# A change to a kernel

A Trainium2 kernel in Tile for eight cores. Each change is traced through the code before it is run; then its result is given, and at the end why.

## The inputs

From the reference program:

~~~python
D_MODEL = 2048
BATCH = 1
SEQ = 256
DEPTH = 1
N_MIXERS = 3
N_HEADS = 16
HEAD_DIM = D_MODEL // N_HEADS
D_FF = 4 * D_MODEL
CONV_WIDTH = 31
MOBA_BLOCK = 256
MOBA_TOPK = 3
MOBA_Q_CHUNK = 16
FOX_Q_BLOCK = 128
NORM_EPS = 1e-6
NEG_INF = -1e30
LAYER_MIXERS = tuple(i % N_MIXERS for i in range(DEPTH))
N_CONV = LAYER_MIXERS.count(0)
N_MOBA = LAYER_MIXERS.count(1)
N_FOX = LAYER_MIXERS.count(2)
kernel_name = 'hybrid_conv_moba_fox_decoder'
_drawn_inputs = setup_float32
def setup_float32(seed: int = 0) -> dict:
    key = jax.random.key(0)
    ks = iter(jax.random.split(key, 32))
    d = D_MODEL
    sd = d ** -0.5
    return {
        'x': _normal(next(ks), (BATCH, SEQ, d), 1.0),
        'c': _normal(next(ks), (BATCH, d), 1.0),
        'norm1_g': 1.0 + _normal(next(ks), (DEPTH, d), 0.02),
        'norm2_g': 1.0 + _normal(next(ks), (DEPTH, d), 0.02),
        'mod_w': _normal(next(ks), (DEPTH, d, 6 * d), 0.5 * sd),
        'mod_b': _normal(next(ks), (DEPTH, 6 * d), 0.02),
        'mlp_w1': _normal(next(ks), (DEPTH, d, D_FF), sd),
        'mlp_w2': _normal(next(ks), (DEPTH, D_FF, d), D_FF ** -0.5),
        'conv_w_in': _normal(next(ks), (N_CONV, d, 2 * d), sd),
        'conv_b_in': _normal(next(ks), (N_CONV, 2 * d), 0.02),
        'conv_dw_w': _normal(next(ks), (N_CONV, CONV_WIDTH, d), CONV_WIDTH ** -0.5),
        'conv_dw_b': _normal(next(ks), (N_CONV, d), 0.02),
        'conv_ln_g': 1.0 + _normal(next(ks), (N_CONV, d), 0.02),
        'conv_ln_b': _normal(next(ks), (N_CONV, d), 0.02),
        'conv_w_out': _normal(next(ks), (N_CONV, d, d), sd),
        'conv_b_out': _normal(next(ks), (N_CONV, d), 0.02),
        'moba_w_qkv': _normal(next(ks), (N_MOBA, d, 3 * d), sd),
        'moba_q_g': 1.0 + _normal(next(ks), (N_MOBA, HEAD_DIM), 0.02),
        'moba_k_g': 1.0 + _normal(next(ks), (N_MOBA, HEAD_DIM), 0.02),
        'moba_w_o': _normal(next(ks), (N_MOBA, d, d), sd),
        'fox_w_in': _normal(next(ks), (N_FOX, d, 4 * d + N_HEADS), sd),
        'fox_b_f': 2.0 + _normal(next(ks), (N_FOX, N_HEADS), 0.5),
        'fox_q_g': 1.0 + _normal(next(ks), (N_FOX, HEAD_DIM), 0.02),
        'fox_k_g': 1.0 + _normal(next(ks), (N_FOX, HEAD_DIM), 0.02),
        'fox_w_o': _normal(next(ks), (N_FOX, d, d), sd),
    }
def setup_float32(seed=0):
    import zlib
    import numpy as np
    out = dict(_drawn_inputs(seed))
    spreads = {}
    factors = {'norm1_g': 4.607,
     'norm2_g': 3.335,
     'conv_b_in': 4.783,
     'conv_ln_g': 4.246,
     'conv_ln_b': 4.767,
     'conv_b_out': 2.942,
     'conv_dw_b': 7.004}
    for name, (base, spread) in spreads.items():
        noise = np.random.default_rng([zlib.crc32(name.encode()), seed]).standard_normal(out[name].shape)
        drawn = base * np.exp(spread * noise) if base else spread * noise
        out[name] = jnp.asarray(drawn.astype(out[name].dtype))
    for name, factor in factors.items():
        out[name] = (out[name] * factor).astype(out[name].dtype)
    return out
def setup_inputs():
    return {k: jnp.asarray(v).astype(jnp.bfloat16) for k, v in setup_float32(0).items()}
~~~

## The kernel

This version passes the check below.

~~~python
from concourse import mybir
import concourse.bass as bass
from concourse.masks import make_identity
BF = mybir.dt.bfloat16
F32 = mybir.dt.float32
AF = mybir.ActivationFunctionType
OP = mybir.AluOpType
AX = mybir.AxisListType
GROUPS = [list(range(8))]
ALL = ("core_a", "core_b", "hbm")
TAPS = 31
EPS = 1e-6
R_DW, R_MODB, R_BIN, R_N1, R_N2, R_DWB, R_LNG, R_LNB, R_BOUT, NROWS = 0, 31, 37, 39, 40, 41, 42, 43, 44, 45
def input_shard_spec():
    return {
        "x": (None, None, ALL),
        "norm1_g": (None, ALL),
        "norm2_g": (None, ALL),
        "conv_dw_w": (None, None, ALL),
        "conv_dw_b": (None, ALL),
        "conv_ln_g": (None, ALL),
        "conv_ln_b": (None, ALL),
        "conv_b_out": (None, ALL),
        "conv_w_out": (None, None, ALL),
        "mlp_w1": (None, None, ALL),
        "mlp_w2": (None, ALL, None),
    }
def sync_dep(tc, frm, to, reason):
    tc.add_manual_dep(
        frm.ins, to.ins.name,
        mybir.DependencyInfo(mybir.DependencyClass.Sync, mybir.DependencyReason.DATA),
        reason=reason,
    )
def kernel(tc, ins, outs):
    nc = tc.nc
    V, A, T, P, S = nc.vector, nc.scalar, nc.tensor, nc.gpsimd, nc.sync
    out = outs[0]
    with (
        tc.sbuf_pool(name="wts", bufs=1) as wp,
        tc.sbuf_pool(name="act", bufs=1) as ap,
        tc.sbuf_pool(name="tmp", bufs=2) as tp,
        tc.psum_pool(name="acc", bufs=6) as accp,
        tc.psum_pool(name="misc", bufs=2) as mp,
    ):
        def acc(name):
            return accp.tile([128, 512], F32, tag="acc", name=name)
        def misc(name, dt=F32, cols=512):
            return mp.tile([128, cols], dt, tag="misc", name=name)
        pid = S.partition_id()
        pida = A.partition_id()
        x_own = ap.tile([128, 2, 256], BF, name="x_own")
        c_row = ap.tile([16, 128], BF, name="c_row")
        crow = ap.tile([64, 256], BF, name="crow")
        modA = wp.tile([128, 16, 512], BF, tag="modab", name="modA")
        modG1 = wp.tile([128, 16, 256], BF, name="modG1")
        modG2 = wp.tile([128, 16, 256], BF, name="modG2")
        w_in = wp.tile([128, 16, 2, 256], BF, tag="w16", name="w_in")
        w_out = wp.tile([128, 16, 256], BF, name="w_out")
        w1 = wp.tile([128, 16, 1024], BF, name="w1")
        S.dma_start(out=x_own[:], in_=ins["x"][0].rearrange("(b p) d -> p b d", p=128))
        S.dma_start(out=c_row[:], in_=ins["c"][0].rearrange("(k p) -> k p", p=128))
        mw = ins["mod_w"][0].rearrange("(k p) n -> p k n", p=128)
        def load_mod(dst, chunk, k0, k1):
            return S.dma_start(out=dst[:, k0:k1, :], in_=mw[:, k0:k1, bass.ds(pid * 256 + 2048 * chunk, 256)])
        for q in range(2):
            for h, ch in ((0, 0), (1, 1)):
                load_mod(modA[:, :, 256 * h:256 * h + 256], ch, 8 * q, 8 * q + 8)
        A.dma_start(out=crow[R_DW:R_DW + 31, :], in_=ins["conv_dw_w"][0])
        A.dma_start(out=crow[R_MODB:R_MODB + 6, :],
                    in_=ins["mod_b"][0].rearrange("(j d) -> j d", j=6)[:, bass.ds(pida * 256, 256)])
        A.dma_start(out=crow[R_BIN:R_BIN + 2, :],
                    in_=ins["conv_b_in"][0].rearrange("(j d) -> j d", j=2)[:, bass.ds(pida * 256, 256)])
        for r, n in ((R_N1, "norm1_g"), (R_N2, "norm2_g"), (R_DWB, "conv_dw_b"),
                     (R_LNG, "conv_ln_g"), (R_LNB, "conv_ln_b"), (R_BOUT, "conv_b_out")):
            A.dma_start(out=crow[r:r + 1, :], in_=ins[n][:, :])
        wi = ins["conv_w_in"][0].rearrange("(k p) (h n) -> p k h n", p=128, h=2)
        def load_win(q):
            for h in range(2):
                yield S.dma_start(out=w_in[:, 4 * q:4 * q + 4, h, :],
                                  in_=wi[:, 4 * q:4 * q + 4, h, bass.ds(pid * 256, 256)])
        win_loads = [d for q in range(4) for d in load_win(q)]
        wo = ins["conv_w_out"][0].rearrange("(k p) n -> p k n", p=128)
        wout_loads = [S.dma_start(out=w_out[:, 8 * q:8 * q + 8, :], in_=wo[:, 8 * q:8 * q + 8, :]) for q in range(2)]
        g1_loads = [load_mod(modG1, 2, 8 * q, 8 * q + 8) for q in range(2)]
        w1r = ins["mlp_w1"][0].rearrange("(k p) n -> p k n", p=128)
        w1v = w1r.rearrange("p (r i) n -> p i r n", i=2)
        w1t = w1.rearrange("p (r i) n -> p i r n", i=2)
        w1_loads = [S.dma_start(out=w1t[:, i, 2 * q:2 * q + 2, :], in_=w1v[:, i, 2 * q:2 * q + 2, :])
                    for i in range(2) for q in range(4)]
        ex = ap.tile([128, 4096], BF, name="ex")
        xT_all = ex.rearrange("p (r j t) -> p r j t", r=8, j=2)
        v_all = ex.rearrange("p (j r t) -> p j r t", r=8, j=2)
        o_all = ex.rearrange("p (q r t) -> p q r t", r=8, q=4)
        sx_all = ap.tile([128, 8, 2], F32, name="sx_all")
        m_all = ap.tile([128, 8, 4], F32, name="m_all")
        ln_all = ap.tile([128, 8, 4], F32, name="ln_all")
        h_all = ap.tile([128, 2, 8, 258], BF, name="h_all")
        s2_all = ap.tile([128, 8, 2], F32, name="s2_all")
        recv = ap.tile([128, 4, 8, 128], BF, name="recv")
        ident = ap.tile([128, 128], BF, name="ident")
        make_identity(nc, ident[:])
        identf = ap.tile([128, 128], F32, name="identf")
        V.tensor_copy(identf[:], ident[:])
        ones_c = ap.tile([128, 1], BF, name="ones_c")
        V.memset(ones_c[:], 1.0)
        ones_f = ap.tile([128, 1], F32, name="ones_f")
        V.memset(ones_f[:], 1.0)
        cpad = ap.tile([128, 16, 32], BF, name="cpad")
        V.memset(cpad[:], 0.0)
        u_pad = ap.tile([128, 2, 288], BF, name="u_pad")
        V.memset(u_pad[:, :, 0:32], 0.0)
        cps = misc("cps", BF, 1024)
        T.transpose(cps[:, 0:16], c_row[:], ident[0:16, 0:16])
        A.activation(cpad[:, :, 0], cps[:, 0:16], AF.Silu)
        xT = ap.tile([128, 2, 256], BF, name="xT")
        xps = misc("xps", BF, 1024)
        for j in range(2):
            for b in range(2):
                T.transpose(xps[:, 256 * j + 128 * b:256 * j + 128 * b + 128],
                            x_own[:, b, 128 * j:128 * j + 128], ident[:])
        V.tensor_copy(xT[:], xps[:, 0:512].rearrange("p (j t) -> p j t", j=2))
        sx = ap.tile([128, 2], F32, name="sx")
        junk = tp.tile([128, 256], F32, tag="junk", name="junk")
        for b in range(2):
            A.activation(junk[:], x_own[:, b, :], AF.Square, accum_out=sx[:, b:b + 1])
        ccol = ap.tile([128, 2, NROWS], F32, name="ccol")
        for j in range(2):
            kps = misc("kps", BF, 1024)
            T.transpose(kps[:, 0:NROWS], crow[0:NROWS, 128 * j:128 * j + 128], ident[0:NROWS, 0:NROWS])
            V.tensor_copy(ccol[:, j, :], kps[:, 0:NROWS])
        def con(row, j=None):
            return ccol[:, :, row] if j is None else ccol[:, j, row:row + 1]
        diag = ap.tile([128, 2, TAPS, 128], BF, name="diag")
        for j in range(2):
            for k in range(TAPS):
                V.tensor_scalar(diag[:, j, k, :], ident[:], con(R_DW + k, j), None, OP.mult)
        with tc.collective(
            replica_groups=GROUPS, sems=17,
            shared_outs=[ex[:], sx_all[:], m_all[:], ln_all[:], h_all[:], s2_all[:], recv[:]],
        ) as cc:
            sems = list(cc.sems)
            def gather(dst, src, pattern="R p f -> S p R f"):
                sem = sems.pop(0)
                n = cc.remote_dma_broadcast_einops(dst, src, remote_sem=sem, repeat=pattern)
                cc.wait_inc(sem, n, acquire=[dst])
            def modvec(w, n, name):
                ps = misc("mv_" + name)
                for k in range(16):
                    g = k % 4
                    T.matmul(ps[32 * g:32 * g + 32, 0:n], lhsT=cpad[:, k, :], rhs=w[:, k, 0:n],
                             start=(k < 4), stop=(k >= 12), tile_position=(0, 32 * g))
                rows = tp.tile([128, 512], F32, tag="mrows", name="mr_" + name)
                A.copy(rows[:, 0:n], ps[:, 0:n])
                cp = misc("mc_" + name)
                for b in range(n // 128):
                    T.matmul(cp[:, b:b + 1], lhsT=rows[:, 128 * b:128 * b + 128], rhs=ones_f[:], start=True, stop=True)
                return cp
            gather(xT_all[:].rearrange("p r j t -> p r (j t)"), xT[:].rearrange("p j t -> p (j t)"))
            gather(sx_all[:], sx[:])
            def rstd_cols(dst, ssum, n):
                t = tp.tile([128, 4], F32, tag="rs", name="rs_t")
                V.tensor_scalar(t[:, 0:n], ssum, 1.0 / 2048, EPS, OP.mult, OP.add)
                A.activation(t[:, 0:n], t[:, 0:n], AF.Sqrt)
                V.reciprocal(dst, t[:, 0:n])
            def row_bcast(ps, col0, col):
                T.transpose(ps[:, col0:col0 + 128], col.to_broadcast([128, 128]), identf[:])
            sxt = ap.tile([128, 2], F32, name="sxt")
            V.tensor_reduce(sxt[:], sx_all[:].rearrange("p r b -> p b r"), AX.X, OP.add)
            r1 = ap.tile([128, 2], F32, name="r1")
            rstd_cols(r1[:], sxt[:], 2)
            rps = misc("rps")
            for b in range(2):
                row_bcast(rps, 128 * b, r1[:, b:b + 1])
            rstd1 = ap.tile([128, 256], F32, name="rstd1")
            V.tensor_copy(rstd1[:], rps[:, 0:256])
            mA = modvec(modA, 512, "a")
            mcol = ap.tile([128, 4], F32, name="mcol")
            V.tensor_tensor(mcol[:, 0:2], mA[:, 0:2], con(R_MODB + 0), OP.add)
            sc1 = tp.tile([128, 2], F32, tag="sc", name="sc1")
            V.tensor_tensor(sc1[:], mA[:, 2:4], con(R_MODB + 1), OP.add)
            V.scalar_tensor_tensor(mcol[:, 2:4], sc1[:], 1.0, con(R_N1), OP.add, OP.mult)
            gather(m_all[:], mcol[:])
            modB = wp.tile([128, 16, 512], BF, tag="modab", name="modB")
            b_loads = [load_mod(modB[:, :, 256 * h:256 * h + 256], 3 + h, 8 * q, 8 * q + 8)
                       for q in range(2) for h in range(2)]
            xg = ap.tile([128, 8, 2, 258], BF, name="xg")
            V.tensor_copy(xg[:, :, :, 256], m_all[:, :, 0:2])
            for r in range(8):
                for j in range(2):
                    V.tensor_scalar(xg[:, r, j, 0:256], xT_all[:, r, j, :], m_all[:, r, 2 + j:3 + j], None, OP.mult)
            u_ps = {}
            for j in range(2):
                for h in range(2):
                    u_ps[h, j] = acc(f"u{h}{j}")
            for k in range(8):
                for j in range(2):
                    for h in range(2):
                        T.matmul(u_ps[h, j][:, 0:257], lhsT=w_in[:, k, h, 128 * j:128 * j + 128],
                                 rhs=xg[:, k // 2, k % 2, 0:257], start=(k == 0), stop=False)
            for j in range(2):
                for h in range(2):
                    for k in range(8, 16):
                        T.matmul(u_ps[h, j][:, 0:257], lhsT=w_in[:, k, h, 128 * j:128 * j + 128],
                                 rhs=xg[:, k // 2, k % 2, 0:257], start=False, stop=(k == 15))
            vf = ap.tile([128, 2, 256], F32, name="vf")
            st_ps = misc("st_ps")
            for j in range(2):
                ba = tp.tile([128, 1], F32, tag="ba", name="ba")
                bg = tp.tile([128, 1], F32, tag="bg", name="bg")
                gz = tp.tile([128, 256], F32, tag="gz", name="gz")
                az = tp.tile([128, 256], F32, tag="az", name="az")
                sg = tp.tile([128, 256], F32, tag="sg", name="sg")
                V.tensor_tensor(gz[:], u_ps[1, j][:, 0:256], rstd1[:], OP.mult)
                V.tensor_tensor(bg[:], u_ps[1, j][:, 256:257], con(R_BIN + 1, j), OP.add)
                A.activation(sg[:], gz[:], AF.Sigmoid, bias=bg[:])
                V.tensor_tensor(az[:], u_ps[0, j][:, 0:256], rstd1[:], OP.mult)
                V.tensor_tensor(ba[:], u_ps[0, j][:, 256:257], con(R_BIN, j), OP.add)
                V.scalar_tensor_tensor(u_pad[:, j, 30:286], az[:], ba[:], sg[:], OP.add, OP.mult)
                cv = acc(f"cv{j}")
                for k in range(TAPS):
                    T.matmul(cv[:, 0:256], lhsT=diag[:, j, k, :], rhs=u_pad[:, j, k:k + 256],
                             start=(k == 0), stop=(k == TAPS - 1))
                v16 = tp.tile([128, 256], BF, tag="v16", name="v16")
                q16 = tp.tile([128, 256], BF, tag="q16", name="q16")
                V.tensor_scalar(v16[:], cv[:, 0:256], con(R_DWB, j), None, OP.add)
                A.activation(q16[:], cv[:, 0:256], AF.Square, bias=con(R_DWB, j))
                A.activation(vf[:, j, :], cv[:, 0:256], AF.Identity, bias=con(R_DWB, j))
                for s, src in enumerate((v16, q16)):
                    for b in range(2):
                        cidx = 4 * j + 2 * s + b
                        T.matmul(st_ps[:, cidx:cidx + 1], lhsT=src[:, 128 * b:128 * b + 128], rhs=ones_c[:],
                                 start=True, stop=True)
            g2_loads = [load_mod(modG2, 5, 8 * q, 8 * q + 8) for q in range(2)]
            w2r = ins["mlp_w2"][0].rearrange("(k p) n -> p k n", p=128)
            w2t = [wp.tile([128, 4, 2048], BF, tag=("w2a", "w16")[q], name=f"w2_{q}") for q in range(2)]
            w2_loads = [S.dma_start(out=w2t[q // 4][:, q % 4, :], in_=w2r[:, q, :]) for q in range(8)]
            st = ap.tile([128, 4], F32, name="st")
            V.tensor_copy(st[:], st_ps[:, 0:4])
            V.tensor_tensor(st[:], st[:], st_ps[:, 4:8], OP.add)
            gather(ln_all[:], st[:])
            lt = ap.tile([128, 4], F32, name="lt")
            V.tensor_reduce(lt[:], ln_all[:].rearrange("p r b -> p b r"), AX.X, OP.add)
            mean = ap.tile([128, 2], F32, name="mean")
            V.tensor_scalar(mean[:], lt[:, 0:2], 1.0 / 2048, None, OP.mult)
            mu2 = ap.tile([128, 2], F32, name="mu2")
            V.tensor_tensor(mu2[:], mean[:], mean[:], OP.mult)
            var = ap.tile([128, 2], F32, name="var")
            V.scalar_tensor_tensor(var[:], lt[:, 2:4], 1.0 / 2048, mu2[:], OP.mult, OP.subtract)
            V.tensor_scalar(var[:], var[:], 0.0, EPS, OP.max, OP.add)
            sd = ap.tile([128, 2], F32, name="sd")
            A.activation(sd[:], var[:], AF.Sqrt)
            rl = ap.tile([128, 2], F32, name="rl")
            V.reciprocal(rl[:], sd[:])
            lps = misc("lps")
            for b in range(2):
                row_bcast(lps, 128 * b, mean[:, b:b + 1])
            for b in range(2):
                row_bcast(lps, 256 + 128 * b, rl[:, b:b + 1])
            vT = ap.tile([128, 2, 256], BF, name="vT")
            for j in range(2):
                z = tp.tile([128, 256], F32, tag="z", name="z")
                V.tensor_tensor(z[:], vf[:, j, :], lps[:, 0:256], OP.subtract)
                V.tensor_tensor(z[:], z[:], lps[:, 256:512], OP.mult)
                A.activation(vT[:, j, :], z[:], AF.Silu, bias=con(R_LNB, j), scale=con(R_LNG, j))
                gather(v_all[:, j], vT[:, j, :])
            mG1 = modvec(modG1, 256, "g1")
            g1p = ap.tile([128, 2], F32, name="g1p")
            V.scalar_tensor_tensor(g1p[:], mG1[:, 0:2], 1.0, con(R_MODB + 2), OP.add, OP.add)
            gb = ap.tile([128, 2], F32, name="gb")
            V.tensor_tensor(gb[:], g1p[:], con(R_BOUT), OP.mult)
            xb = ap.tile([128, 2, 256], F32, name="xb")
            for i in range(2):
                V.tensor_scalar(xb[:, i, :], xT[:, i, :], gb[:, i:i + 1], None, OP.add)
            mB = modvec(modB, 512, "b")
            hs = ap.tile([128, 2, 258], BF, name="hs")
            V.memset(hs[:, :, 257:258], 0.0)
            V.tensor_tensor(hs[:, :, 256], mB[:, 0:2], con(R_MODB + 3), OP.add)
            sc2 = tp.tile([128, 2], F32, tag="sc", name="sc2")
            V.tensor_tensor(sc2[:], mB[:, 2:4], con(R_MODB + 4), OP.add)
            gs2 = ap.tile([128, 2], F32, name="gs2")
            V.scalar_tensor_tensor(gs2[:], sc2[:], 1.0, con(R_N2), OP.add, OP.mult)
            y_ps = [acc(f"y{i}") for i in range(2)]
            def wout_mm(i, j, r):
                T.matmul(y_ps[i][:, 0:256], lhsT=w_out[:, 2 * r + j, 128 * i:128 * i + 128], rhs=v_all[:, j, r, :],
                         start=(j == 0 and r == 0), stop=(j == 1 and r == 7))
            for r in range(8):
                for i in range(2):
                    wout_mm(i, 0, r)
            for i in range(2):
                for r in range(8):
                    wout_mm(i, 1, r)
            x1T = ap.tile([128, 2, 256], F32, name="x1T")
            s2_ps = misc("s2_ps")
            for i in range(2):
                V.scalar_tensor_tensor(x1T[:, i, :], y_ps[i][:, 0:256], g1p[:, i:i + 1], xb[:, i, :], OP.mult, OP.add)
                A.activation(hs[:, i, 0:256], x1T[:, i, :], AF.Copy, scale=gs2[:, i:i + 1])
                gather(h_all[:, i], hs[:, i, :])
                sq = tp.tile([128, 256], BF, tag="sq", name="sq")
                A.activation(sq[:], x1T[:, i, :], AF.Square)
                for b in range(2):
                    T.matmul(s2_ps[:, 2 * i + b:2 * i + b + 1], lhsT=sq[:, 128 * b:128 * b + 128], rhs=ones_c[:],
                             start=True, stop=True)
            s2 = ap.tile([128, 2], F32, name="s2")
            V.tensor_copy(s2[:], s2_ps[:, 0:2])
            V.tensor_tensor(s2[:], s2[:], s2_ps[:, 2:4], OP.add)
            gather(s2_all[:], s2[:])
            s2t = ap.tile([128, 2], F32, name="s2t")
            V.tensor_reduce(s2t[:], s2_all[:].rearrange("p r b -> p b r"), AX.X, OP.add)
            r2 = ap.tile([128, 2], F32, name="r2")
            rstd_cols(r2[:], s2t[:], 2)
            r2ps = misc("r2ps")
            for b in range(2):
                row_bcast(r2ps, 128 * b, r2[:, b:b + 1])
            rstd2 = ap.tile([128, 256], F32, name="rstd2")
            V.tensor_copy(rstd2[:], r2ps[:, 0:256])
            x1t = ap.tile([128, 2, 256], F32, name="x1t")
            for b in range(2):
                xp = misc("xp")
                for i in range(2):
                    T.transpose(xp[:, 128 * i:128 * i + 128], x1T[:, i, 128 * b:128 * b + 128], identf[:])
                V.tensor_copy(x1t[:, b, :], xp[:, 0:256])
            u2 = ap.tile([128, 8, 256], BF, name="u2")
            def w1_mm(ps, f, i, r, start, stop):
                T.matmul(ps[:, 0:257], lhsT=w1[:, 2 * r + i, 128 * f:128 * f + 128], rhs=h_all[:, i, r, 0:257],
                         start=start, stop=stop)
            def w1_post(ps, f):
                b = tp.tile([128, 1], F32, tag="b1", name="b1")
                z = tp.tile([128, 256], F32, tag="z1", name="z1")
                V.tensor_copy(b[:], ps[:, 256:257])
                V.tensor_tensor(z[:], ps[:, 0:256], rstd2[:], OP.mult)
                V.tensor_scalar(z[:], z[:], b[:], 0.0, OP.add, OP.max)
                A.activation(u2[:, f, :], z[:], AF.Square)
            f_ps = [acc(f"f{f}") for f in range(6)]
            for r in range(8):
                for f in range(6):
                    w1_mm(f_ps[f], f, 0, r, r == 0, False)
            for f in range(6):
                for r in range(8):
                    w1_mm(f_ps[f], f, 1, r, False, r == 7)
                w1_post(f_ps[f], f)
            for f in range(6, 8):
                ps = acc(f"f{f}")
                for i in range(2):
                    for r in range(8):
                        w1_mm(ps, f, i, r, i == 0 and r == 0, i == 1 and r == 7)
                w1_post(ps, f)
            mG2 = modvec(modG2, 256, "g2")
            g2p = ap.tile([128, 2], F32, name="g2p")
            V.scalar_tensor_tensor(g2p[:], mG2[:, 0:2], 1.0, con(R_MODB + 5), OP.add, OP.add)
            g2ps = misc("g2ps")
            for i in range(2):
                row_bcast(g2ps, 128 * i, g2p[:, i:i + 1])
            g2b = ap.tile([128, 256], F32, name="g2b")
            V.tensor_copy(g2b[:], g2ps[:, 0:256])
            part = ap.tile([128, 4, 8, 128], BF, name="part")
            w2v = [w[:].rearrange("p k (s h c) -> p k h s c", s=8, h=2) for w in w2t]
            for b in range(2):
                for h in range(2):
                    pc = 2 * b + h
                    for g in range(2):
                        ps = acc(f"o{pc}{g}")
                        for f in range(8):
                            T.matmul(ps[:], lhsT=u2[:, f, 128 * b:128 * b + 128], rhs=w2v[f // 4][:, f % 4, h, 4 * g:4 * g + 4, :],
                                     start=(f == 0), stop=(f == 7))
                        dst = part[:, pc, 4 * g:4 * g + 4, :].rearrange("p s c -> p (s c)")
                        if g == 0:
                            A.copy(dst, ps[:])
                        else:
                            V.tensor_copy(dst, ps[:])
                    sem = sems.pop(0)
                    n = cc.remote_dma_broadcast_einops(recv[:, pc], part[:, pc], remote_sem=sem,
                                                       rearrange="R p S f -> S p R f")
                    cc.wait_inc(sem, n, acquire=[recv[:, pc]])
                    sp = misc("sum")
                    for r in range(8):
                        T.matmul(sp[:, 0:128], lhsT=ident[:], rhs=recv[:, pc, r, :], start=(r == 0), stop=(r == 7))
                    ft = tp.tile([128, 128], F32, tag="ft", name="ft")
                    V.tensor_tensor(ft[:], sp[:, 0:128], g2b[:, 128 * h:128 * h + 128], OP.mult)
                    fo = tp.tile([128, 128], BF, tag="fo", name="fo")
                    V.tensor_tensor(fo[:], ft[:], x1t[:, b, 128 * h:128 * h + 128], OP.add)
                    gather(o_all[:, pc], fo[:])
                    S.dma_start(
                        out=out[0, 128 * b:128 * b + 128, :].rearrange("p (r h c) -> p h r c", r=8, h=2)[:, h],
                        in_=o_all[:, pc])
~~~

## The check

Each version is built for the chip and then run in the instruction-level simulator with its race detector on. The run must end, and the outputs must be finite and agree with the reference within bounds. A version can fail by a data race, a semaphore race, a deadlock, NaN or inf, wrong values, a read of memory that it has not written, or a refusal by the build. The simulator fills memory that was never written with NaN and refuses most reads of bytes that still belong to an earlier tile. Tile gives a tile its slot at its first write; tiles of one tag take their slots in the order in which the code first writes them, while other ready work may be reordered; a deadlock over slots is found when the kernel is built. The race detector takes semaphore waits and drains, with what follows from them, as order. Queue order serves between TensorE's matmuls and transposes, except in the row-tile case below; on another engine it does not order a compute instruction's write after an earlier compute instruction's read, whatever the distance. It also counts as data races, when nothing orders them, two engines on one PSUM bank and 32-partition quadrant, reads included; two matmuls from different row tiles of one tiling mode into one bank and quadrant; and two Pool instructions in which different Q7 cores both read or both write the same 16 partitions, the cores being counted from each operand's start partition. A wait on an engine's compute instruction covers its earlier compute instructions. Most reads of SBUF or PSUM bytes last written under another tensor's name are refused, padding included.

## Change 1, to the kernel above

~~~diff
--- before.py
+++ after.py
@@ -51,58 +51,69 @@
         x_own = ap.tile([128, 2, 256], BF, name="x_own")
         c_row = ap.tile([16, 128], BF, name="c_row")
         crow = ap.tile([64, 256], BF, name="crow")
-        modA = wp.tile([128, 16, 512], BF, tag="modab", name="modA")
-        modG1 = wp.tile([128, 16, 256], BF, name="modG1")
-        modG2 = wp.tile([128, 16, 256], BF, name="modG2")
+        modSC = wp.tile([128, 16, 256], BF, tag="ma", name="modSC")
+        modSH = wp.tile([128, 16, 256], BF, tag="mb", name="modSH")
         w_in = wp.tile([128, 16, 2, 256], BF, tag="w16", name="w_in")
         w_out = wp.tile([128, 16, 256], BF, name="w_out")
+        modG1 = wp.tile([128, 16, 256], BF, name="modG1")
         w1 = wp.tile([128, 16, 1024], BF, name="w1")
+        mw = ins["mod_w"][0].rearrange("(k p) n -> p k n", p=128)
+        loads = []
+        def load(dst, src, gate=None, eng=S):
+            d = eng.dma_start(out=dst, in_=src)
+            if len(loads) >= 3:
+                sync_dep(tc, d, loads[-3], "throttle")
+            if gate is not None:
+                sync_dep(tc, d, gate, "exchange first")
+            loads.append(d)
+            return d
+        def load_mod(dst, chunk, gate=None):
+            for q in range(2):
+                load(dst[:, 8 * q:8 * q + 8, :], mw[:, 8 * q:8 * q + 8, bass.ds(pid * 256 + 2048 * chunk, 256)],
+                     gate if q == 0 else None)
         S.dma_start(out=x_own[:], in_=ins["x"][0].rearrange("(b p) d -> p b d", p=128))
         S.dma_start(out=c_row[:], in_=ins["c"][0].rearrange("(k p) -> k p", p=128))
-        mw = ins["mod_w"][0].rearrange("(k p) n -> p k n", p=128)
-        def load_mod(dst, chunk, k0, k1):
-            return S.dma_start(out=dst[:, k0:k1, :], in_=mw[:, k0:k1, bass.ds(pid * 256 + 2048 * chunk, 256)])
-        for q in range(2):
-            for h, ch in ((0, 0), (1, 1)):
-                load_mod(modA[:, :, 256 * h:256 * h + 256], ch, 8 * q, 8 * q + 8)
-        A.dma_start(out=crow[R_DW:R_DW + 31, :], in_=ins["conv_dw_w"][0])
+        load_mod(modSC, 1)
         A.dma_start(out=crow[R_MODB:R_MODB + 6, :],
                     in_=ins["mod_b"][0].rearrange("(j d) -> j d", j=6)[:, bass.ds(pida * 256, 256)])
         A.dma_start(out=crow[R_BIN:R_BIN + 2, :],
                     in_=ins["conv_b_in"][0].rearrange("(j d) -> j d", j=2)[:, bass.ds(pida * 256, 256)])
+        A.dma_start(out=crow[R_DW:R_DW + 31, :], in_=ins["conv_dw_w"][0])
         for r, n in ((R_N1, "norm1_g"), (R_N2, "norm2_g"), (R_DWB, "conv_dw_b"),
                      (R_LNG, "conv_ln_g"), (R_LNB, "conv_ln_b"), (R_BOUT, "conv_b_out")):
             A.dma_start(out=crow[r:r + 1, :], in_=ins[n][:, :])
         wi = ins["conv_w_in"][0].rearrange("(k p) (h n) -> p k h n", p=128, h=2)
-        def load_win(q):
+        def load_win(k0, k1, gate=None):
             for h in range(2):
-                yield S.dma_start(out=w_in[:, 4 * q:4 * q + 4, h, :],
-                                  in_=wi[:, 4 * q:4 * q + 4, h, bass.ds(pid * 256, 256)])
-        win_loads = [d for q in range(4) for d in load_win(q)]
+                load(w_in[:, k0:k1, h, :], wi[:, k0:k1, h, bass.ds(pid * 256, 256)], gate)
+                gate = None
         wo = ins["conv_w_out"][0].rearrange("(k p) n -> p k n", p=128)
-        wout_loads = [S.dma_start(out=w_out[:, 8 * q:8 * q + 8, :], in_=wo[:, 8 * q:8 * q + 8, :]) for q in range(2)]
-        g1_loads = [load_mod(modG1, 2, 8 * q, 8 * q + 8) for q in range(2)]
         w1r = ins["mlp_w1"][0].rearrange("(k p) n -> p k n", p=128)
         w1v = w1r.rearrange("p (r i) n -> p i r n", i=2)
         w1t = w1.rearrange("p (r i) n -> p i r n", i=2)
-        w1_loads = [S.dma_start(out=w1t[:, i, 2 * q:2 * q + 2, :], in_=w1v[:, i, 2 * q:2 * q + 2, :])
-                    for i in range(2) for q in range(4)]
+        w2r = ins["mlp_w2"][0].rearrange("(k p) n -> p k n", p=128)
         ex = ap.tile([128, 4096], BF, name="ex")
         xT_all = ex.rearrange("p (r j t) -> p r j t", r=8, j=2)
         v_all = ex.rearrange("p (j r t) -> p j r t", r=8, j=2)
-        o_all = ex.rearrange("p (q r t) -> p q r t", r=8, q=4)
+        o_all = ex.rearrange("p (q r t) -> p q r t", r=8, q=2)
         sx_all = ap.tile([128, 8, 2], F32, name="sx_all")
-        m_all = ap.tile([128, 8, 4], F32, name="m_all")
+        m_all = ap.tile([128, 8, 2], F32, name="m_all")
+        sh_all = ap.tile([128, 8, 2], F32, name="sh_all")
         ln_all = ap.tile([128, 8, 4], F32, name="ln_all")
         h_all = ap.tile([128, 2, 8, 258], BF, name="h_all")
         s2_all = ap.tile([128, 8, 2], F32, name="s2_all")
-        recv = ap.tile([128, 4, 8, 128], BF, name="recv")
+        recv = ap.tile([128, 2, 8, 256], BF, name="recv")
         ident = ap.tile([128, 128], BF, name="ident")
         make_identity(nc, ident[:])
         identf = ap.tile([128, 128], F32, name="identf")
         V.tensor_copy(identf[:], ident[:])
+        id32 = ap.tile([128, 32], BF, name="id32")
+        with nc.allow_low_precision("a 0/1 pattern"):
+            V.tensor_reduce(id32[:], ident[:].rearrange("p (j c) -> p c j", j=4), AX.X, OP.add)
         ones_c = ap.tile([128, 1], BF, name="ones_c")
-        V.memset(ones_c[:], 1.0)
+        V.memset(ones_c[:], 1.0 / 2048)
+        shpad = ap.tile([128, 16, 32], BF, name="shpad")
+        P.memset(shpad[:], 0.0)
         ones_f = ap.tile([128, 1], F32, name="ones_f")
         V.memset(ones_f[:], 1.0)
         cpad = ap.tile([128, 16, 32], BF, name="cpad")
@@ -118,7 +129,7 @@
             for b in range(2):
                 T.transpose(xps[:, 256 * j + 128 * b:256 * j + 128 * b + 128],
                             x_own[:, b, 128 * j:128 * j + 128], ident[:])
-        V.tensor_copy(xT[:], xps[:, 0:512].rearrange("p (j t) -> p j t", j=2))
+        xT_copy = V.tensor_copy(xT[:], xps[:, 0:512].rearrange("p (j t) -> p j t", j=2))
         sx = ap.tile([128, 2], F32, name="sx")
         junk = tp.tile([128, 256], F32, tag="junk", name="junk")
         for b in range(2):
@@ -130,24 +141,24 @@
             V.tensor_copy(ccol[:, j, :], kps[:, 0:NROWS])
         def con(row, j=None):
             return ccol[:, :, row] if j is None else ccol[:, j, row:row + 1]
-        diag = ap.tile([128, 2, TAPS, 128], BF, name="diag")
+        diag = ap.tile([128, 2, TAPS, 32], BF, name="diag")
         for j in range(2):
-            for k in range(TAPS):
-                V.tensor_scalar(diag[:, j, k, :], ident[:], con(R_DW + k, j), None, OP.mult)
+            P.tensor_tensor(diag[:, j], id32[:].unsqueeze(1).to_broadcast([128, TAPS, 32]),
+                            ccol[:, j, R_DW:R_DW + TAPS].unsqueeze(2).to_broadcast([128, TAPS, 32]), OP.mult)
         with tc.collective(
-            replica_groups=GROUPS, sems=17,
-            shared_outs=[ex[:], sx_all[:], m_all[:], ln_all[:], h_all[:], s2_all[:], recv[:]],
+            replica_groups=GROUPS, sems=18,
+            shared_outs=[ex[:], sx_all[:], m_all[:], sh_all[:], ln_all[:], h_all[:], s2_all[:], recv[:]],
         ) as cc:
             sems = list(cc.sems)
             def gather(dst, src, pattern="R p f -> S p R f"):
                 sem = sems.pop(0)
                 n = cc.remote_dma_broadcast_einops(dst, src, remote_sem=sem, repeat=pattern)
                 cc.wait_inc(sem, n, acquire=[dst])
-            def modvec(w, n, name):
+            def modvec(w, n, name, lhs=cpad):
                 ps = misc("mv_" + name)
                 for k in range(16):
                     g = k % 4
-                    T.matmul(ps[32 * g:32 * g + 32, 0:n], lhsT=cpad[:, k, :], rhs=w[:, k, 0:n],
+                    T.matmul(ps[32 * g:32 * g + 32, 0:n], lhsT=lhs[:, k, :], rhs=w[:, k, 0:n],
                              start=(k < 4), stop=(k >= 12), tile_position=(0, 32 * g))
                 rows = tp.tile([128, 512], F32, tag="mrows", name="mr_" + name)
                 A.copy(rows[:, 0:n], ps[:, 0:n])
@@ -157,6 +168,7 @@
                 return cp
             gather(xT_all[:].rearrange("p r j t -> p r (j t)"), xT[:].rearrange("p j t -> p (j t)"))
             gather(sx_all[:], sx[:])
+            load_win(0, 2, xT_copy)
             def rstd_cols(dst, ssum, n):
                 t = tp.tile([128, 4], F32, tag="rs", name="rs_t")
                 V.tensor_scalar(t[:, 0:n], ssum, 1.0 / 2048, EPS, OP.mult, OP.add)
@@ -173,53 +185,77 @@
                 row_bcast(rps, 128 * b, r1[:, b:b + 1])
             rstd1 = ap.tile([128, 256], F32, name="rstd1")
             V.tensor_copy(rstd1[:], rps[:, 0:256])
-            mA = modvec(modA, 512, "a")
-            mcol = ap.tile([128, 4], F32, name="mcol")
-            V.tensor_tensor(mcol[:, 0:2], mA[:, 0:2], con(R_MODB + 0), OP.add)
+            mA = modvec(modSC, 256, "sc1")
+            mcol = ap.tile([128, 2], F32, name="mcol")
             sc1 = tp.tile([128, 2], F32, tag="sc", name="sc1")
-            V.tensor_tensor(sc1[:], mA[:, 2:4], con(R_MODB + 1), OP.add)
-            V.scalar_tensor_tensor(mcol[:, 2:4], sc1[:], 1.0, con(R_N1), OP.add, OP.mult)
+            V.tensor_tensor(sc1[:], mA[:, 0:2], con(R_MODB + 1), OP.add)
+            m_op = V.scalar_tensor_tensor(mcol[:], sc1[:], 1.0, con(R_N1), OP.add, OP.mult)
             gather(m_all[:], mcol[:])
-            modB = wp.tile([128, 16, 512], BF, tag="modab", name="modB")
-            b_loads = [load_mod(modB[:, :, 256 * h:256 * h + 256], 3 + h, 8 * q, 8 * q + 8)
-                       for q in range(2) for h in range(2)]
-            xg = ap.tile([128, 8, 2, 258], BF, name="xg")
-            V.tensor_copy(xg[:, :, :, 256], m_all[:, :, 0:2])
+            load_win(2, 6, m_op)
+            load_win(6, 10)
+            load_win(10, 16)
+            load_mod(modSH, 0)
+            for q in range(2):
+                load(w_out[:, 8 * q:8 * q + 8, :], wo[:, 8 * q:8 * q + 8, :])
+            load_mod(modG1, 2)
+            xg = ap.tile([128, 8, 2, 256], BF, name="xg")
             for r in range(8):
                 for j in range(2):
-                    V.tensor_scalar(xg[:, r, j, 0:256], xT_all[:, r, j, :], m_all[:, r, 2 + j:3 + j], None, OP.mult)
+                    V.tensor_scalar(xg[:, r, j, :], xT_all[:, r, j, :], m_all[:, r, j:j + 1], None, OP.mult)
+            mS = modvec(modSH, 256, "sh1")
+            shcol = ap.tile([128, 2], F32, name="shcol")
+            V.tensor_tensor(shcol[:], mS[:, 0:2], con(R_MODB + 0), OP.add)
+            gather(sh_all[:], shcol[:])
+            V.tensor_copy(shpad[:, :, 0], sh_all[:].rearrange("p r j -> p (r j)"))
             u_ps = {}
             for j in range(2):
                 for h in range(2):
                     u_ps[h, j] = acc(f"u{h}{j}")
-            for k in range(8):
+            def s1(j, h, k):
+                T.matmul(u_ps[h, j][:, 0:256], lhsT=w_in[:, k, h, 128 * j:128 * j + 128],
+                         rhs=xg[:, k // 2, k % 2, :], start=(k == 0), stop=(k == 15))
+            for k in range(12):
                 for j in range(2):
                     for h in range(2):
-                        T.matmul(u_ps[h, j][:, 0:257], lhsT=w_in[:, k, h, 128 * j:128 * j + 128],
-                                 rhs=xg[:, k // 2, k % 2, 0:257], start=(k == 0), stop=False)
+                        s1(j, h, k)
             for j in range(2):
-                for h in range(2):
-                    for k in range(8, 16):
-                        T.matmul(u_ps[h, j][:, 0:257], lhsT=w_in[:, k, h, 128 * j:128 * j + 128],
-                                 rhs=xg[:, k // 2, k % 2, 0:257], start=False, stop=(k == 15))
+                for h in (1, 0):
+                    for k in range(12, 16):
+                        s1(j, h, k)
+                if j == 0:
+                    bps = modvec(w_in[:].rearrange("p k h n -> p k (h n)"), 512, "sh1w", shpad)
+                    bcol = ap.tile([128, 4], F32, name="bcol")
+                    V.tensor_tensor(bcol[:].rearrange("p (h j) -> p j h", h=2),
+                                    bps[:, 0:4].rearrange("p (h j) -> p j h", h=2), ccol[:, :, R_BIN:R_BIN + 2], OP.add)
+            modB = [wp.tile([128, 16, 256], BF, tag=("ma", "mb")[q], name=f"modB{q}") for q in range(2)]
+            load_mod(modB[0], 4)
             vf = ap.tile([128, 2, 256], F32, name="vf")
             st_ps = misc("st_ps")
             for j in range(2):
-                ba = tp.tile([128, 1], F32, tag="ba", name="ba")
-                bg = tp.tile([128, 1], F32, tag="bg", name="bg")
                 gz = tp.tile([128, 256], F32, tag="gz", name="gz")
                 az = tp.tile([128, 256], F32, tag="az", name="az")
                 sg = tp.tile([128, 256], F32, tag="sg", name="sg")
                 V.tensor_tensor(gz[:], u_ps[1, j][:, 0:256], rstd1[:], OP.mult)
-                V.tensor_tensor(bg[:], u_ps[1, j][:, 256:257], con(R_BIN + 1, j), OP.add)
-                A.activation(sg[:], gz[:], AF.Sigmoid, bias=bg[:])
+                A.activation(sg[:], gz[:], AF.Sigmoid, bias=bcol[:, 2 + j:3 + j])
                 V.tensor_tensor(az[:], u_ps[0, j][:, 0:256], rstd1[:], OP.mult)
-                V.tensor_tensor(ba[:], u_ps[0, j][:, 256:257], con(R_BIN, j), OP.add)
-                V.scalar_tensor_tensor(u_pad[:, j, 30:286], az[:], ba[:], sg[:], OP.add, OP.mult)
+                V.scalar_tensor_tensor(u_pad[:, j, 30:286], az[:], bcol[:, j:j + 1], sg[:], OP.add, OP.mult)
+                cps = [acc(f"cp{j}{q}") for q in range(2)]
+                for s in range(8):
+                    for i in range(4):
+                        for g in range(4):
+                            k = 4 * s + g
+                            if k < TAPS:
+                                T.matmul(cps[i // 2][32 * g:32 * g + 32, 256 * (i % 2):256 * (i % 2) + 256],
+                                         lhsT=diag[32 * i:32 * i + 32, j, k, :],
+                                         rhs=u_pad[32 * i:32 * i + 32, j, k:k + 256],
+                                         start=(s == 0), stop=(k + 4 >= TAPS), tile_position=(32 * i, 32 * g))
+                pt = tp.tile([128, 1024], BF, tag="pt", name="pt")
+                A.copy(pt[:, 0:512], cps[0][:])
+                V.tensor_copy(pt[:, 512:1024], cps[1][:])
                 cv = acc(f"cv{j}")
-                for k in range(TAPS):
-                    T.matmul(cv[:, 0:256], lhsT=diag[:, j, k, :], rhs=u_pad[:, j, k:k + 256],
-                             start=(k == 0), stop=(k == TAPS - 1))
+                for i in range(4):
+                    T.matmul(cv[32 * i:32 * i + 32, 0:256], lhsT=id32[:], rhs=pt[:, 256 * i:256 * i + 256],
+                             start=True, stop=True, tile_position=(0, 32 * i))
                 v16 = tp.tile([128, 256], BF, tag="v16", name="v16")
                 q16 = tp.tile([128, 256], BF, tag="q16", name="q16")
                 V.tensor_scalar(v16[:], cv[:, 0:256], con(R_DWB, j), None, OP.add)
@@ -230,22 +266,17 @@
                         cidx = 4 * j + 2 * s + b
                         T.matmul(st_ps[:, cidx:cidx + 1], lhsT=src[:, 128 * b:128 * b + 128], rhs=ones_c[:],
                                  start=True, stop=True)
-            g2_loads = [load_mod(modG2, 5, 8 * q, 8 * q + 8) for q in range(2)]
-            w2r = ins["mlp_w2"][0].rearrange("(k p) n -> p k n", p=128)
-            w2t = [wp.tile([128, 4, 2048], BF, tag=("w2a", "w16")[q], name=f"w2_{q}") for q in range(2)]
-            w2_loads = [S.dma_start(out=w2t[q // 4][:, q % 4, :], in_=w2r[:, q, :]) for q in range(8)]
             st = ap.tile([128, 4], F32, name="st")
             V.tensor_copy(st[:], st_ps[:, 0:4])
-            V.tensor_tensor(st[:], st[:], st_ps[:, 4:8], OP.add)
+            st_op = V.tensor_tensor(st[:], st[:], st_ps[:, 4:8], OP.add)
             gather(ln_all[:], st[:])
             lt = ap.tile([128, 4], F32, name="lt")
             V.tensor_reduce(lt[:], ln_all[:].rearrange("p r b -> p b r"), AX.X, OP.add)
-            mean = ap.tile([128, 2], F32, name="mean")
-            V.tensor_scalar(mean[:], lt[:, 0:2], 1.0 / 2048, None, OP.mult)
+            mean = lt
             mu2 = ap.tile([128, 2], F32, name="mu2")
-            V.tensor_tensor(mu2[:], mean[:], mean[:], OP.mult)
+            V.tensor_tensor(mu2[:], lt[:, 0:2], lt[:, 0:2], OP.mult)
             var = ap.tile([128, 2], F32, name="var")
-            V.scalar_tensor_tensor(var[:], lt[:, 2:4], 1.0 / 2048, mu2[:], OP.mult, OP.subtract)
+            V.tensor_tensor(var[:], lt[:, 2:4], mu2[:], OP.subtract)
             V.tensor_scalar(var[:], var[:], 0.0, EPS, OP.max, OP.add)
             sd = ap.tile([128, 2], F32, name="sd")
             A.activation(sd[:], var[:], AF.Sqrt)
@@ -261,7 +292,7 @@
                 z = tp.tile([128, 256], F32, tag="z", name="z")
                 V.tensor_tensor(z[:], vf[:, j, :], lps[:, 0:256], OP.subtract)
                 V.tensor_tensor(z[:], z[:], lps[:, 256:512], OP.mult)
-                A.activation(vT[:, j, :], z[:], AF.Silu, bias=con(R_LNB, j), scale=con(R_LNG, j))
+                v_op = A.activation(vT[:, j, :], z[:], AF.Silu, bias=con(R_LNB, j), scale=con(R_LNG, j))
                 gather(v_all[:, j], vT[:, j, :])
             mG1 = modvec(modG1, 256, "g1")
             g1p = ap.tile([128, 2], F32, name="g1p")
@@ -271,14 +302,21 @@
             xb = ap.tile([128, 2, 256], F32, name="xb")
             for i in range(2):
                 V.tensor_scalar(xb[:, i, :], xT[:, i, :], gb[:, i:i + 1], None, OP.add)
-            mB = modvec(modB, 512, "b")
+            load_mod(modB[1], 3, v_op)
             hs = ap.tile([128, 2, 258], BF, name="hs")
             V.memset(hs[:, :, 257:258], 0.0)
-            V.tensor_tensor(hs[:, :, 256], mB[:, 0:2], con(R_MODB + 3), OP.add)
+            mB = modvec(modB[0], 256, "sc2")
             sc2 = tp.tile([128, 2], F32, tag="sc", name="sc2")
-            V.tensor_tensor(sc2[:], mB[:, 2:4], con(R_MODB + 4), OP.add)
+            V.tensor_tensor(sc2[:], mB[:, 0:2], con(R_MODB + 4), OP.add)
             gs2 = ap.tile([128, 2], F32, name="gs2")
             V.scalar_tensor_tensor(gs2[:], sc2[:], 1.0, con(R_N2), OP.add, OP.mult)
+            gg = ap.tile([128, 2], F32, name="gg")
+            V.tensor_tensor(gg[:], g1p[:], gs2[:], OP.mult)
+            xbg = ap.tile([128, 2, 256], F32, name="xbg")
+            for i in range(2):
+                V.tensor_scalar(xbg[:, i, :], xb[:, i, :], gs2[:, i:i + 1], None, OP.mult)
+            for q in range(2):
+                load(w1t[:, 0, 2 * q:2 * q + 2, :], w1v[:, 0, 2 * q:2 * q + 2, :])
             y_ps = [acc(f"y{i}") for i in range(2)]
             def wout_mm(i, j, r):
                 T.matmul(y_ps[i][:, 0:256], lhsT=w_out[:, 2 * r + j, 128 * i:128 * i + 128], rhs=v_all[:, j, r, :],
@@ -289,12 +327,15 @@
             for i in range(2):
                 for r in range(8):
                     wout_mm(i, 1, r)
+            mB = modvec(modB[1], 256, "sh2")
+            V.tensor_tensor(hs[:, :, 256], mB[:, 0:2], con(R_MODB + 3), OP.add)
             x1T = ap.tile([128, 2, 256], F32, name="x1T")
             s2_ps = misc("s2_ps")
             for i in range(2):
+                h_op = V.scalar_tensor_tensor(hs[:, i, 0:256], y_ps[i][:, 0:256], gg[:, i:i + 1], xbg[:, i, :],
+                                              OP.mult, OP.add)
+                gather(h_all[:, i], hs[:, i, :])
                 V.scalar_tensor_tensor(x1T[:, i, :], y_ps[i][:, 0:256], g1p[:, i:i + 1], xb[:, i, :], OP.mult, OP.add)
-                A.activation(hs[:, i, 0:256], x1T[:, i, :], AF.Copy, scale=gs2[:, i:i + 1])
-                gather(h_all[:, i], hs[:, i, :])
                 sq = tp.tile([128, 256], BF, tag="sq", name="sq")
                 A.activation(sq[:], x1T[:, i, :], AF.Square)
                 for b in range(2):
@@ -304,6 +345,16 @@
             V.tensor_copy(s2[:], s2_ps[:, 0:2])
             V.tensor_tensor(s2[:], s2[:], s2_ps[:, 2:4], OP.add)
             gather(s2_all[:], s2[:])
+            gate = h_op
+            for i in range(2):
+                for q in range(2 * (1 - i), 4):
+                    load(w1t[:, i, 2 * q:2 * q + 2, :], w1v[:, i, 2 * q:2 * q + 2, :], gate)
+                    gate = None
+            w2t = [wp.tile([128, 4, 2048], BF, tag=("w16", "w2b")[q], name=f"w2_{q}") for q in range(2)]
+            modG2 = wp.tile([128, 16, 256], BF, tag="ma", name="modG2")
+            for f in range(8):
+                load(w2t[f // 4][:, f % 4, :], w2r[:, f, :])
+            load_mod(modG2, 5)
             s2t = ap.tile([128, 2], F32, name="s2t")
             V.tensor_reduce(s2t[:], s2_all[:].rearrange("p r b -> p b r"), AX.X, OP.add)
             r2 = ap.tile([128, 2], F32, name="r2")
@@ -352,33 +403,42 @@
                 row_bcast(g2ps, 128 * i, g2p[:, i:i + 1])
             g2b = ap.tile([128, 256], F32, name="g2b")
             V.tensor_copy(g2b[:], g2ps[:, 0:256])
-            part = ap.tile([128, 4, 8, 128], BF, name="part")
-            w2v = [w[:].rearrange("p k (s h c) -> p k h s c", s=8, h=2) for w in w2t]
-            for b in range(2):
-                for h in range(2):
-                    pc = 2 * b + h
-                    for g in range(2):
-                        ps = acc(f"o{pc}{g}")
-                        for f in range(8):
-                            T.matmul(ps[:], lhsT=u2[:, f, 128 * b:128 * b + 128], rhs=w2v[f // 4][:, f % 4, h, 4 * g:4 * g + 4, :],
-                                     start=(f == 0), stop=(f == 7))
-                        dst = part[:, pc, 4 * g:4 * g + 4, :].rearrange("p s c -> p (s c)")
-                        if g == 0:
-                            A.copy(dst, ps[:])
-                        else:
-                            V.tensor_copy(dst, ps[:])
-                    sem = sems.pop(0)
-                    n = cc.remote_dma_broadcast_einops(recv[:, pc], part[:, pc], remote_sem=sem,
-                                                       rearrange="R p S f -> S p R f")
-                    cc.wait_inc(sem, n, acquire=[recv[:, pc]])
-                    sp = misc("sum")
-                    for r in range(8):
-                        T.matmul(sp[:, 0:128], lhsT=ident[:], rhs=recv[:, pc, r, :], start=(r == 0), stop=(r == 7))
-                    ft = tp.tile([128, 128], F32, tag="ft", name="ft")
-                    V.tensor_tensor(ft[:], sp[:, 0:128], g2b[:, 128 * h:128 * h + 128], OP.mult)
-                    fo = tp.tile([128, 128], BF, tag="fo", name="fo")
-                    V.tensor_tensor(fo[:], ft[:], x1t[:, b, 128 * h:128 * h + 128], OP.add)
-                    gather(o_all[:, pc], fo[:])
-                    S.dma_start(
-                        out=out[0, 128 * b:128 * b + 128, :].rearrange("p (r h c) -> p h r c", r=8, h=2)[:, h],
-                        in_=o_all[:, pc])
+            part = ap.tile([128, 2, 8, 256], BF, name="part")
+            w2v = [w[:].rearrange("p k (s c) -> p k s c", s=8) for w in w2t]
+            def w2_mm(ps, f, b, s0, ns, c0, nc_):
+                T.matmul(ps[:], lhsT=u2[:, f, 128 * b:128 * b + 128],
+                         rhs=w2v[f // 4][:, f % 4, s0:s0 + ns, c0:c0 + nc_], start=(f == 0), stop=(f == 7))
+            def evac(n, dst, ps):
+                (A.copy if n % 2 == 0 else V.tensor_copy)(dst, ps)
+            def reduce_piece(b, c0, n):
+                sem = sems.pop(0)
+                rv, pt_ = recv[:, b, :, c0:c0 + n], part[:, b, :, c0:c0 + n]
+                inc = cc.remote_dma_broadcast_einops(rv, pt_, remote_sem=sem, rearrange="R p S f -> S p R f")
+                cc.wait_inc(sem, inc, acquire=[rv])
+                sp = misc("sum")
+                for r in range(8):
+                    T.matmul(sp[:, 0:n], lhsT=ident[:], rhs=recv[:, b, r, c0:c0 + n], start=(r == 0), stop=(r == 7))
+                ft = tp.tile([128, 256], F32, tag="ft", name="ft")
+                V.tensor_tensor(ft[:, 0:n], sp[:, 0:n], g2b[:, c0:c0 + n], OP.mult)
+                fo = tp.tile([128, 256], BF, tag="fo", name="fo")
+                V.tensor_tensor(fo[:, 0:n], ft[:, 0:n], x1t[:, b, c0:c0 + n], OP.add)
+                gather(o_all[:, b, :, c0:c0 + n], fo[:, 0:n])
+            def store(b):
+                S.dma_start(out=out[0, 128 * b:128 * b + 128, :].rearrange("p (r c) -> p r c", r=8), in_=o_all[:, b])
+            ps0 = [acc(f"o0{g}") for g in range(4)]
+            for f in range(8):
+                for g in range(4):
+                    w2_mm(ps0[g], f, 0, 2 * g, 2, 0, 256)
+            for g in range(4):
+                evac(g, part[:, 0, 2 * g:2 * g + 2, :].rearrange("p s c -> p (s c)"), ps0[g][:])
+            reduce_piece(0, 0, 256)
+            store(0)
+            for h in range(2):
+                for g in range(2):
+                    ps = acc(f"o1{h}{g}")
+                    for f in range(8):
+                        w2_mm(ps, f, 1, 4 * g, 4, 128 * h, 128)
+                    evac(g, part[:, 1, 4 * g:4 * g + 4, 128 * h:128 * h + 128],
+                         ps[:].rearrange("p (s c) -> p s c", s=4))
+                reduce_piece(1, 128 * h, 128)
+            store(1)
~~~

### Trace

1. Hunks in order.
 - Weights: modA splits into modSC (tag "ma") and modSH ("mb"). `load` adds a throttle edge to `loads[-3]` and optional gates.
 - o_all becomes q=2 with t=256, m_all [128,8,2], sh_all new, recv [128,2,8,256].
 - id32 and shpad are new. ones_c is filled with 1/2048.
 - diag shrinks to [128,2,31,32] and is built on Pool. sems goes from 17 to 18.
 - modvec takes `lhs`. m_all now carries the scale only, and the shift goes through shpad and w_in into bcol.
 - The convolution becomes 32x32 tiles into two acc banks, then pt, then cv.
 - The LayerNorm statistics lose their 1/2048 factors. v_op, gg, xbg and h_op are new.
 - w1, w2 and modG2 loads move. modB becomes two tiles on "ma" and "mb". The tail becomes three pieces.

2. Loads and tags. "ma" holds modSC, modB0, modG2; "mb" holds modSH, modB1; "w16" holds w_in, w2_0. Could a slot wait for a load that is throttled behind it? modB0's load needs modvec sc1 finished, which needs only modSC. modB1's load is gated by v_op and needs modSH's modvec; modSH's load was issued earlier. w2_0 needs the last w_in reader, modvec sh1w, which precedes h_op. modG2 needs modvec sc2, whose operands are loaded before the w1 gate. With `sync_dep(tc, d, ...)` meaning that d comes after its second argument, as the reasons "throttle" and "exchange first" say, no cycle appears.

3. Space. The weight pool goes from 16+8+8+16+8+32+16 = 104 KiB to 8+8+16+8+8+32+16 = 96 KiB per partition, and diag from 15.5 to about 4 KiB. pt adds 4 KiB and xbg 2 KiB. There is no growth.

4. Semaphores. xT, sx, m, sh, ln, v twice, h twice and s2 pop 10. Three pieces pop two each, 6. The sum is 16 of 18, so no pop fails and none is shared.

5. id32[p,c] sums ident over four blocks and is 1 where p mod 32 = c; each sum has at most one nonzero term and sits under `allow_low_precision`. The Pool `tensor_tensor` reads and writes SBUF only, on all 128 partitions, into disjoint diag[:, j]. shpad is memset on Pool, then column 0 is written by VectorE from sh_all, whose layout r,j matches k = 2r+j. All of these bytes are written first under their own names.

6. The shift path. `modvec(w_in..., 512, "sh1w", shpad)` uses K=128 with tile_position (0,32g): one row tile and four column tiles, each into its own quadrant. start covers k<4, one per quadrant. The result's columns 0..3 are (h,j), matching `(h j)` in bcol. bcol[:, 2+j] is the gate half, as the Sigmoid needs. This closes.

7. Acc slots in the convolution. u_ps takes four, cps two, which makes six. cv0 needs a seventh, taking the slot of a u tile read by gz or az at j=0, both earlier work. No slot deadlock follows.

8. The convolution's banks. Each acc tile is [128,512] F32, 2 KiB, one bank. The write is `cps[i // 2][32 * g:32 * g + 32, 256 * (i % 2):256 * (i % 2) + 256]` with `tile_position=(32 * i, 32 * g)`.
 - s=0, i=0, g=0: k=0, row tile 0, bank cps[0], quadrant 0, columns 0..255.
 - s=0, i=1, g=0: k=0, row tile 32, bank cps[0], quadrant 0, columns 256..511.
 - s=4, i=2 and i=3, g=1: k=17, row tiles 64 and 96, both in cps[1], quadrant 1.
 - s=7, g=2: k=30, the last tap; g=3 gives k=31, skipped, so g=3 stops at k=27.

 Do row tiles 0 and 32 reach one bank and quadrant without order? Both are TensorE instructions on one queue, four instructions apart, and no wait stands between them. Queue order does not serve across row tiles. The Trainium skill's PSUM page says that different row tiles may not access one bank at the same time and that software must synchronise them; it measured PSUM_COLLISION for this pattern in one bank and quadrant. Disjoint columns give no protection. Under the check, it is a data race on every schedule, from the first trip.

9. The start flags in the same loop. At s=0 the i=1 matmul has start=True and, by the same PSUM page, clears the whole bank in quadrant g, columns 0..255 included. At s=1 the i=0 matmul (start=False) finds its bits clear and overwrites tap g. So on a chip taps 0..3 are lost for channel blocks i=0 and i=2: finite wrong values, even if the race were ignored.

10. ones_c. It is 1/2048 now. For ln, lt is already a mean, and `mean = lt` with the removed factors agrees. The other reader is s2_ps: `rhs=ones_c[:]` gives sums divided by 2048, yet `rstd_cols(r2[:], s2t[:], 2)` is unchanged and multiplies by 1.0 / 2048 again. r2 comes out about sqrt(2048) = 45 times too large, and u2, being squared, about 2048 times. This is a second source of wrong values, felt only at the end of the run.

11. Rest of the tail. o_all[:, b, :, c0:c0+n], recv and part agree at [8,256] per b; 2*8*256 = 4096 matches ex. rhs `w2v[...][s0:s0+2, 0:256]` and `[4 of s, 128]` are both 512 columns. The stores come after their gathers. `hs[:, :, 256]` from modvec sh2 is written before the h gather. Nothing further fails here.

12. Weighing. No build refusal or slot cycle emerged. The row-tile pairs of step 8 are unordered on every schedule and occur in the convolution, ahead of any comparison of outputs; the double 1/2048 would show only in the values. The forecast is a data race, on the PSUM banks cps[0] and cps[1].

Verdict before the run: it fails with a data race (chance of passing: 2 in 100).

### Result

The version failed with a data race.

~~~text
concourse.bass_interp.WorkerRaceCondition: Worker process crashed during simulation: 1 (exit code 1), 2 (exit code 1), 3 (exit code 1), 4 (exit code 1), 5 (exit code 1), 6 (exit code 1), 7 (exit code 1), 8 (exit code 1)
Worker 1 raised bass_rust.PsumBankConflict: PSUM bank conflict (core 0): PE WRITE(cp00_398) and the earlier PE WRITE(cp00_398) both use PSUM bank 2, partitions 0-31, and nothing orders them: the earlier instruction is PE instruction #250 and engine PE is only synchronized with PE instructions through #248. PSUM collision: two Tensor Engine matmuls from different row tiles (stationary operands at SBUF partitions 0 and 32, tiling mode 32x32) write the same PSUM bank quadrant (partitions 0-31 and 0-31) without ordering. The PE array runs different row tiles of one tiling mode concurrently; on trn [cut]
Prior Instruction I-400 :  PE Matmult wait:S[DVE_88]>=40 out=[dt.float32@cp00_398_set:[[512, 32], [1, 256]]] in=[dt.bfloat16@u_pad_160_set:[[576, 32], [1, 256]], dt.bfloat16@diag_183_set:[[1984, 32], [1, 32]]] start_tensor_calc=True stop_tensor_calc=False tile_size=(32, 32) tile_position=(0, 0) ldweights=False  layer=timed_kernel
Current Instruction I-404 :  PE Matmult out=[dt.float32@cp00_398_set+256:[[512, 32], [1, 256]]] in=[dt.bfloat16@u_pad_160_set+18432:[[576, 32], [1, 256]], dt.bfloat16@diag_183_set+63488:[[1984, 32], [1, 32]]] start_tensor_calc=True stop_tensor_calc=False tile_size=(32, 32) tile_position=(32, 0) ldweights=False  layer=timed_kernel
Prior Instruction Traceback:
File "kernel.py", line 248, in kernel
T.matmul(cps[i // 2][32 * g:32 * g + 32, 256 * (i % 2):256 * (i % 2) + 256],
~~~

## Trying a fix

Step 8 found it: I-400 and I-404 are its s=0, g=0 matmuls for i=0 and i=1, both into cp00, bank 2, partitions 0-31. One bank per row tile also cures step 9; step 10's doubled 1 / 2048 is mended in `rstd_cols`.

~~~diff
--- before.py
+++ after.py
@@ -170,7 +170,7 @@
             gather(sx_all[:], sx[:])
             load_win(0, 2, xT_copy)
-            def rstd_cols(dst, ssum, n):
+            def rstd_cols(dst, ssum, n, scale=1.0 / 2048):
                 t = tp.tile([128, 4], F32, tag="rs", name="rs_t")
-                V.tensor_scalar(t[:, 0:n], ssum, 1.0 / 2048, EPS, OP.mult, OP.add)
+                V.tensor_scalar(t[:, 0:n], ssum, scale, EPS, OP.mult, OP.add)
                 A.activation(t[:, 0:n], t[:, 0:n], AF.Sqrt)
                 V.reciprocal(dst, t[:, 0:n])
@@ -240,5 +240,5 @@
                 V.tensor_tensor(az[:], u_ps[0, j][:, 0:256], rstd1[:], OP.mult)
                 V.scalar_tensor_tensor(u_pad[:, j, 30:286], az[:], bcol[:, j:j + 1], sg[:], OP.add, OP.mult)
-                cps = [acc(f"cp{j}{q}") for q in range(2)]
+                cps = [acc(f"cp{j}{q}") for q in range(4)]
                 for s in range(8):
                     for i in range(4):
@@ -246,11 +246,11 @@
                             k = 4 * s + g
                             if k < TAPS:
-                                T.matmul(cps[i // 2][32 * g:32 * g + 32, 256 * (i % 2):256 * (i % 2) + 256],
+                                T.matmul(cps[i][32 * g:32 * g + 32, 0:256],
                                          lhsT=diag[32 * i:32 * i + 32, j, k, :],
                                          rhs=u_pad[32 * i:32 * i + 32, j, k:k + 256],
                                          start=(s == 0), stop=(k + 4 >= TAPS), tile_position=(32 * i, 32 * g))
                 pt = tp.tile([128, 1024], BF, tag="pt", name="pt")
-                A.copy(pt[:, 0:512], cps[0][:])
-                V.tensor_copy(pt[:, 512:1024], cps[1][:])
+                for i in range(4):
+                    (A.copy if i % 2 == 0 else V.tensor_copy)(pt[:, 256 * i:256 * i + 256], cps[i][:, 0:256])
                 cv = acc(f"cv{j}")
                 for i in range(4):
@@ -359,5 +359,5 @@
             V.tensor_reduce(s2t[:], s2_all[:].rearrange("p r b -> p b r"), AX.X, OP.add)
             r2 = ap.tile([128, 2], F32, name="r2")
-            rstd_cols(r2[:], s2t[:], 2)
+            rstd_cols(r2[:], s2t[:], 2, 1.0)
             r2ps = misc("r2ps")
             for b in range(2):
~~~

Each `cps` tile now receives one row tile, whose four column tiles use separate quadrants, so neither collision nor cleared bits remain within it. Acc needs six slots at j=0: two free, two from u tiles already read, two still holding j=1's u tiles; cv0 takes a slot that a copy into pt frees. r2 is scaled once. The remaining risks are rounding in the bf16 pt and an unseen fault in the rewritten tail. Chance of passing: 85 in 100.

The patched version passed the check.

The run confirms that the version with all hunks together passes; it was not run on a chip. The patch cures the collision without a wait between the row tiles. The `r2` hunk was not tested alone. The patch gives up bank packing: four half-used `acc` tiles per `j` instead of two full ones, and four copies into `pt` instead of two. The doubled factor could also be mended by a separate vector of ones for `s2_ps`.

## Why change 1 failed

The deciding rule is in the Trainium skill's PSUM page: different row tiles may not write one bank and quadrant at once, and software must order them. Before the change each convolution matmul contracted over all 128 partitions, so only one row tile existed and queue order sufficed. A chip would be harmed: that page reports error 1004 at four or more fp32 columns per matmul, and these have 256.

The trace in hindsight. The forecast of a data race was right, and step 8 decided it.

Step 9's lost taps were not run to. The patched version has a bank per `i`, so that fault is gone too.

Step 10's doubled 1/2048 was not run to on its own either. The patched version removes it with `rstd_cols(r2[:], s2t[:], 2, 1.0)`, while `scale=1.0 / 2048` stays for r1.

Step 2 rested on the argument order of `sync_dep`, read from its reason strings. The result, met in simulation after a build, shows no slot cycle found while building.

One detail of step 2 is false: it calls modvec sh1w the last reader of w_in, but the `s1` matmuls of j=1, `k in range(12, 16)`, are written after it and read w_in too. They also precede h_op, so the step's conclusion and the forecast are not touched.

To carry over. When a change splits a matmul into row tiles, list the bank and quadrant of every output for each row position: two row tiles of one tiling mode need a wait or an explicit drain between their matmuls into one bank and quadrant, even at disjoint columns, or else separate banks or quadrants, and a start flag there also clears the other tile's written bits.
